# A change to a kernel

A Trainium2 kernel in raw Bass. Each change is traced through the code before it is run; then its result is given, and at the end why.

## The inputs

From the reference program:

~~~python
D_MODEL = 1024
BATCH = 1
SEQ = 256
DEPTH = 2
HEAD_DIM = 64
N_HEADS = D_MODEL // HEAD_DIM
N_HEADS_A = N_HEADS // 4
N_HEADS_B = N_HEADS // 4
N_HEADS_C = N_HEADS - N_HEADS_A - N_HEADS_B
WIDTH_A = N_HEADS_A * HEAD_DIM
WIDTH_B = N_HEADS_B * HEAD_DIM
WIDTH_C = N_HEADS_C * HEAD_DIM
DIFF_DIM = HEAD_DIM // 2
ROPE_THETA = 500000.0
ROPE_FRACTION = 4
Q_BLOCK = 128
MOBA_BLOCK = 256
MOBA_TOPK = 3
MOBA_Q_CHUNK = 32
DILATED_PATTERNS = ((128, 1), (512, 4), (2048, 16))
SW_BLOCK = 128
D_FF = ((8 * D_MODEL // 3 + 255) // 256) * 256
CONV_WIDTH = 3
EPS = 1e-6
NEG_INF = -1e30
DEPTH_2 = 1
SSM_WIDTH = D_MODEL // 2
SSM_GROUP = 16
SSM_GROUPS = SSM_WIDTH // SSM_GROUP
SSM_STATE = 64
DT_MIN = 1e-3
DT_MAX = 1e-1
ATTN_HEADS = 8
ATTN_KV_HEADS = 2
ATTN_WIDTH = ATTN_HEADS * HEAD_DIM
IDX_HEADS = 8
IDX_DIM = 32
TOPK_MAX = 256
ROPE_THETA_2 = 10000.0
NEG_BIG = -1e30
PEER_HEADS = 8
PEER_KEYS = 128
PEER_EXPERTS = PEER_KEYS * PEER_KEYS
PEER_KEY_DIM = 128
PEER_TOPK = 16
def setup_inputs(seed=0):
    out = dict(first_inputs(seed))
    for name, value in second_inputs(seed + 1).items():
        if name != "x":
            out[name + "_2"] = value
    return out
def setup_inputs(seed=0):
    import zlib
    import numpy as np
    out = dict(_drawn_inputs(seed))
    spreads = {}
    factors = {'a_re_2': 200.0,
     'norm_f_g_2': 22.961,
     'a_im_2': 32.4,
     'log_dt_2': 34.992,
     'b_re_2': 35.432,
     'b_im_2': 35.992,
     'c_re_2': 38.952,
     'c_im_2': 38.976}
    for name, (base, spread) in spreads.items():
        noise = np.random.default_rng([zlib.crc32(name.encode()), seed]).standard_normal(out[name].shape)
        drawn = base * np.exp(spread * noise) if base else spread * noise
        out[name] = __import__('jax').numpy.asarray(drawn.astype(out[name].dtype))
    for name, factor in factors.items():
        out[name] = (out[name] * factor).astype(out[name].dtype)
    return out
~~~

## The kernel

This version passes the check below. Parts that the changes do not touch are left out, as marked.

~~~python
import math
from contextlib import ExitStack
import numpy as np
import concourse.bass as bass
from concourse import mybir
F32 = mybir.dt.float32
F32R = mybir.dt.float32r
I32 = mybir.dt.int32
U32 = mybir.dt.uint32
BF16 = mybir.dt.bfloat16
ALU = mybir.AluOpType
ACTF = mybir.ActivationFunctionType
AX = mybir.AxisListType.X
EPS = 1e-6
NEG = -1e30
TAKEN = -3e38
# ... lines 17 to 25 left out
K_ID, K_IOTA, K_MC, K_MD, K_CA, K_SA, K_CI, K_SI, K_INV, K_T = 0, 128, 256, 768, 1280, 1344, 1408, 1440, 1472, 1484
# ... lines 27 to 38 left out
    def up(self, *events):
        self.n += self.step
        for ev in events:
            self.values[ev] = self.n
        return self.sem
# ... lines 44 to 46 left out
    def wait_ge(self, signal, *events):
        if not events:
            value = signal.n
        elif self.counting:
            value = 0
        else:
            value = max(signal.values[ev] for ev in events)
        if value > self.met.get(signal.name, 0):
            self.met[signal.name] = value
            self.e.wait_ge(signal.sem, value)
class Count:
    def then_inc(self, sem, n):
        return self
# ... lines 60 to 65 left out
def tcols(t):
    return slice(t * 128, (t + 1) * 128)
ALLC = slice(0, 256)
def program(nc, x_d, pos_d, consts_d, smalls_d, win_d, wout_d, wup_d, wdown_d, rows_d, wu_d, wqkv_d, wqk_d, wga_d, wsm_d,
            wglu_d, wsu_d, wau_d, wout2_d, wpq_d, keys_d, ut_d, vt_d, out_d, spill_d):
    with ExitStack() as ctx:
        def scoped(where, name, n, dt=F32):
            return where.enter_context(nc.sbuf_tensor(name, [128, n], dt))
# ... lines 74 to 83 left out
        tab_s = scoped(early, "tab", 8192)
# ... lines 85 to 100 left out
        gates = scoped(sc_2, "gates", 4096)[:, :].rearrange("p (t n) -> p t n", t=2)
        proj = scoped(sc_2, "proj", 2128)[:, :].rearrange("p (t n) -> p t n", t=2)
        uT = scoped(sc_2, "uT", 1024)[:, :].rearrange("p (i t) -> p i t", i=4)
        qT2 = scoped(sc_2, "qT2", 2304)[:, :].rearrange("p (k t) -> p k t", k=9)
        ssb = scoped(sc_2, "ssb", 2560)[:, :]
        BT = scoped(sc_2, "BT", 1024)[:, :].rearrange("p (j i s) -> p j i s", j=2, i=4)
        cw = scoped(sc_2, "cw", 1024)[:, :]
        gy = scoped(sc_2, "gy", 1024)[:, :].rearrange("p (i t) -> p i t", i=4)
        ssv = scoped(sc_2, "ssv", 1536)[:, :]
# ... lines 110 to 117 left out
        banks = [ctx.enter_context(nc.psum_tensor(f"bank{i}", [128, 512], F32)) for i in range(8)]
        def signal(name, step=1):
            return Signal(ctx.enter_context(nc.semaphore(name)), name, step)
        pe_out, act_out, dve_out, pool_out = [signal(n) for n in ("pe_out", "act_out", "dve_out", "pool_out")]
# ... lines 122 to 127 left out
        plan, first = [], {}
# ... lines 129 to 159 left out
        held, halves_of, before, halved = [], [], {}, {}
# ... lines 161 to 210 left out
        def unit_pair(i, k, kt, cols):
            return [w.rearrange("p (k c) -> p k c", k=kt)[:, k, cols] for w in (high_of(i), low_of(i))]
# ... lines 213 to 215 left out
        hTh = hh[:, :].rearrange("p (k t) -> p k t", k=8)
# ... lines 217 to 226 left out
        def con(c, n):
            return con_s[:, c - 128:c - 128 + n]
        def sml(c, n):
            return sml_s[:, c:c + n]
        def hT(k, cols):
            return hTh[:, k, cols], hTl[:, k, cols]
        iota = con(K_IOTA, 128)
        maskC = con(K_MC, 512).rearrange("p (t k) -> p t k", t=2)
# ... lines 235 to 254 left out
        m8 = stat(8)
# ... lines 256 to 272 left out
        for t in range(2):
            for h in range(4):
                o = 64 * (h % 2)
                maps1.append((t + 1, qkT[o:o + 64, 4 + h // 2, tcols(t)], qkT[o:o + 64, 6 + h // 2, 0:128 * t + 128],
                              [qkv[:, k, 1280 + 64 * h:1344 + 64 * h] for k in range(2)],
                              maskC[:, t, 0:128 * t + 128], 0.125, outs["B"][t], 256 * t + 64 * h, "B"))
        for t in range(2):
            for h in range(8):
                o = 64 * (h % 2)
                maps1.append((t + 1, qkT[o:o + 64, 8 + h // 2, tcols(t)], qkT[o:o + 64, 12 + h // 2, 0:128 * t + 128],
# ... lines 283 to 301 stand in the diff
        srcs2 = [proj[:, :, 128 * j:128 * j + 128] for j in range(4)]
        srcs2 += [kk_s.rearrange("p (t c) -> p t c", t=2)[:, :, 128 * j:128 * j + 128] for j in range(2)]
        srcs2 += [proj[:, :, 768 + 128 * j:896 + 128 * j] for j in range(2)]
        srcs2 += [ki_s.rearrange("p (t c) -> p t c", t=2)]
        maps2 = []
        for t in range(2):
# ... lines 308 to 321 left out
        S = RT(4096).rearrange("p (t n c) -> p t n c", t=2, n=16)
# ... lines 323 to 331 left out
        sel = RT(256).rearrange("p (a n) -> p a n", a=2)
# ... lines 333 to 344 left out
        bank_of = {}
        def ps(*item):
            return banks[bank_of[item]][:, :]
        def quad(bank, n=4):
# ... lines 349 to 358 left out
        def sp(q):
            for i in range(n_units):
# ... lines 361 to 363 left out
                elif j is not None:
                    q.wait_ge(used_by(j), ("used", j))
                q.e.dma_start(raw_of(i), plan[i][0]).then_inc(slot_in[slot[i]].up(("raw", i)), 16)
            for t in range(2):
                q.wait_ge(dve_out, ("fin", t))
                q.e.dma_start(out_d[tcols(t), :], x[:, t, :]).then_inc(out_sent.up(("out", t)), 16)
            q.wait_ge(out_sent, ("out", 0), ("out", 1))
        def pe(p):
            emptied = [None] * 8
            turn = [0]
            def rot(of=range(8)):
                turn[0] += 1
                return list(of)[turn[0] % len(of)]
            def claim(b):
                if emptied[b]:
                    p.wait_ge(emptied[b][0], *emptied[b][1:])
            def mm(out, pairs):
                for i, (l, r) in enumerate(pairs):
                    m = p.e.matmul(out, l, r, start=i == 0, stop=i == len(pairs) - 1)
                return m
            def mm3(out, lhs, rhs, start, stop, ready=None):
                n = len(lhs)
                for i in range(n):
                    if ready:
                        ready(i)
                    for j, (a, b) in enumerate(((0, 0), (0, 1), (1, 0))):
                        m = p.e.matmul(out, lhs[i][a], rhs[i][b], start=start and i == 0 and j == 0, stop=stop and i == n - 1 and j == 2)
                return m
            def unit(i):
                if plan[i][2]:
                    p.wait_ge(lo_out(i), ("lo", i))
                else:
                    p.wait_ge(slot_in[slot[i]], ("raw", i))
# ... lines 397 to 407 left out
            def by_tokens(tag, u0, n_slabs, cw, nu, kper, off, ready, empties, of=range(8), skew=(), between=None):
# ... lines 409 to 432 left out
            def by_features(tag, u0, n_slabs, kt, c2, off, ready, empties):
                for n in range(n_slabs):
                    i = u0 + n
                    unit(i)
                    for c in range(c2):
                        b = rot()
                        claim(b)
                        m = mm3(banks[b][:, 0:256], [unit_pair(i, k, kt, tcols(c)) for k in range(kt)],
                                [hT(off + k, ALLC) for k in range(kt)], True, True, ready)
                        bank_of[tag, c2 * n + c] = b
                        emptied[b] = empties(c2 * n + c)
                        m.then_inc(pe_out.up(("mm", tag, c2 * n + c), ("used", i) if c == c2 - 1 else None), 1)
            def run(gen):
                for _ in gen:
                    pass
# ... lines 448 to 451 left out
            def scores(tag, maps, i, ready):
                nk, qT, kT = maps[i][0:3]
# ... lines 454 to 466 left out
            def weighted(tag, maps, buf, i):
                nk, v, ob, oc = maps[i][0], maps[i][3], maps[i][6], maps[i][7]
# ... lines 469 to 475 left out
            for L in range(DEPTH):
# ... lines 477 to 528 left out
                for f in range(NTILE):
                    b = rot()
                    claim(b)
                    for half in range(2):
# ... lines 533 to 536 left out
                        m.then_inc(pe_out.up(("used", i), ("up", L, f, half)), 1)
# ... lines 538 to 540 left out
                for f, t in down_order:
# ... lines 542 to 544 left out
                    for n in range(2):
# ... lines 546 to 548 left out
                        p.wait_ge(pool_out, ("y", L, f))
                        m = mm3(banks[b][:, :], [(yTh[:, f, tcols(t)], yTl[:, f, tcols(t)])], [unit_pair(i, 0, 1, slice(n * 512, (n + 1) * 512))],
                                f == 0, f == NTILE - 1)
                        if f == NTILE - 1:
                            bank_of["down", L, t, n] = b
                            emptied[b] = (dve_out, ("xd", L, t, n))
                            m.then_inc(pe_out.up(("down", L, t, n), ("used", i) if t and n else None), 1)
                        elif t and n:
                            m.then_inc(pe_out.up(("used", i)), 1)
# ... lines 558 to 561 left out
            for j in range(2):
                b = rot()
                claim(b)
                p.wait_ge(dve_out, "Br")
                for i in range(4):
                    m = p.e.transpose(banks[b][:, i * 128:(i + 1) * 128], Br[j][:, 4 * i:4 * i + 4, :].rearrange("p n c -> p (n c)"), ids[:, :])
# ... lines 568 to 577 stand in the diff
                b = 4 + n % 2
                claim(b)
                o = 32 * (n % 4)
                p.wait_ge(dve_out, ("BT", 0), ("ev", "u", 2))
                p.wait_ge(act_out, ("BT", 1), ("ev", "u", 3))
                for j in range(2):
                    m = mm(banks[b][:, 256 * j:256 * j + 256], [(BT[o:o + 32, j, n // 4, :], uT[o:o + 32, n // 4, :])])
                m.then_inc(pe_out.up(("bu", n)), 1)
                bank_of["bu", n] = b
                emptied[b] = (dve_out, ("prod", n))
            def state_out(n):
                yb = 6 + n // 4 % 2
                o = 32 * (n % 4)
# ... lines 591 to 616 stand in the diff
                        m = p.e.transpose(banks[b][:, s * 256 + t * 128:s * 256 + t * 128 + 128], srcs2[j + s][:, t, :], ids[:, :])
# ... lines 618 to 638 stand in the diff
                if c < 16:
                    scores("d", maps2, c, sel_ready)
                if 0 <= c - 2 < 16:
# ... lines 642 to 647 stand in the diff
            run(by_tokens("wau", first["wau"], 2, 512, 2, 2, 0, ready_tokens("ya"), lambda n, t: (dve_out, ("ga", n, t))))
            turned("me", gates, 8, (0, 1), lambda t: (dve_out, ("me", 1, 1)))
            run(by_tokens("wout2", first["wout2"], 2, 512, 4, 2, 0, ready_tokens("me"), lambda n, t: (dve_out, ("xa", 2, t, n)), skew=(0, 1)))
            turned(("f", 2), gates[:, :, 1024:2048], 8, (0, 1), lambda t: (dve_out, ("nrm", ("f", 2), t)))
            by_features("pq", first["wpq"], 16, 8, 1, 0, ready_both(("f", 2)), lambda c: (act_out if c % 2 else dve_out, ("ev", "pq", c)))
            u = first["keys"]
            for t in range(2):
                for n in range(0, 16, 4):
# ... lines 656 to 663 left out
                    m.then_inc(pe_out.up(("S", t, n), *([("used", u), ("used", u + 1)] if t and n == 12 else [])), 1)
                    bank_of["S", t, n] = b
                    emptied[b] = (act_out if n // 4 % 2 else dve_out, ("S", t, n))
            def hidden(j):
# ... lines 668 to 671 left out
                m.then_inc(pe_out.up(("used", i), ("hid", j)), 1)
                emptied[b] = (dve_out, ("HG", j)) if gated_before(j) else (act_out, ("H", j))
            def sel_turned(t):
# ... lines 675 to 679 left out
                m.then_inc(pe_out.up(("sel", t)), 1)
# ... lines 681 to 691 left out
            def down(js):
                for t in range(2):
                    for j in js:
# ... lines 695 to 698 left out
                        for n in range(2):
# ... lines 700 to 704 left out
                            if t and n:
                                m.then_inc(pe_out.up(("used", i), ("V", j), ("Vend", t) if j == 127 else None), 1)
# ... lines 707 to 717 left out
        def act(a):
# ... lines 719 to 722 left out
            def stream(i):
                while at[0] <= until[i]:
                    u = at[0]
                    at[0] += 1
                    if plan[u][2]:
                        a.wait_ge(slot_in[slot[u]], ("raw", u))
                        if halves_of[u] is not None:
                            a.wait_ge(pe_out, ("used", halves_of[u]))
                        a.e.activation(high_of(u), raw_of(u), ACTF.Copy).then_inc(act_hi.up(("hi", u)), 1)
            def do(out, src, f, ev, **kw):
                a.e.activation(out, src, f, **kw).then_inc(act_out.up(ev), 1)
# ... lines 734 to 755 left out
            def exps(tag, maps, buf, i):
                nk, scale = maps[i][0], maps[i][5]
# ... lines 758 to 762 left out
            def weights_copied(tag, maps, buf, i):
                nk = maps[i][0]
# ... lines 765 to 781 left out
            for L in range(DEPTH):
# ... lines 783 to 816 left out
                def y_high(f):
                    a.wait_ge(pool_out, ("ym", L, f))
                    do(yTh[:, f, :], cb[f % 4][0], ACTF.Copy, ("yh", L, f))
                for f in range(NTILE):
                    stream(first["wup", L] + 2 * f)
                    stream(first["wup", L] + 2 * f + 1)
                    if f >= 4:
                        a.wait_ge(pool_out, ("y", L, f - 4))
# ... lines 825 to 827 left out
                        do(cb[f % 4][half], ps("up", L, f)[:, 256 * half:256 * half + 256], ACTF.Identity, ("c", L, f, half), scale=col[:, 2:3], bias=col[:, 3:4])
# ... lines 829 to 848 left out
            a.wait_ge(pe_out, ("used", first["wdown", 1] + NTILE - 1))
            a.e.dma_start(ssb[:, 0:1024], wsm_d[:, 0:1024]).then_inc(wsb_in.up("wsb"), 16)
# ... lines 851 to 854 left out
            for c in range(4):
                if c % 2:
                    a.wait_ge(pe_out, ("mm", "u", c))
# ... lines 858 to 861 left out
            def projections():
                for n in range(2):
                    for h in range(4):
                        if h == 3:
                            for t in range(2):
                                a.wait_ge(pe_out, ("mm", "wqkv", n, t))
                                do(proj[:, t, n * 512:(n + 1) * 512], ps("wqkv", n, t), ACTF.Copy, ("ev", "wqkv", n, t))
                        stream(first["wqkv"] + 4 * n + h)
                        yield
                for t in range(2):
                    a.wait_ge(pe_out, ("mm", "wqk", 0, t))
                    do(proj[:, t, 1024:1064], ps("wqk", 0, t)[:, 0:40], ACTF.Copy, ("ev", "wqk", 0, t))
                stream(first["wqk"])
                yield
                for n in range(4):
                    for h in range(4):
                        if h == 3:
                            for t in range(2):
                                a.wait_ge(pe_out, ("mm", "wga", n, t))
# ... lines 881 to 923 stand in the diff
            turned("me", (0, 1), 2)
            for h in range(4):
                stream(first["wout2"] + h)
            stream_to_norm(("f", 2), first["wout2"] + 4, first["row", "f", 2], gates[:, :, 1024:2048], ("xa", 2))
            a.wait_ge(dve_out, ("nrm", ("f", 2), 1))
            a.e.dma_start(spill_d, xs[:, :]).then_inc(spilled.up("spill"), 16)
            for c in range(16):
                if c % 2:
                    a.wait_ge(pe_out, ("mm", "pq", c))
# ... lines 933 to 937 left out
                    do(S[:, t, n:n + 4, :], quad(ps("S", t, n)), ACTF.Copy, ("S", t, n))
# ... lines 939 to 978 left out
        def dve(v):
            at = [0]
            def stream(i):
                while at[0] <= until[i]:
                    u = at[0]
                    at[0] += 1
                    if plan[u][2] and lower[u] == "d":
                        v.wait_ge(act_hi, ("hi", u))
                        v.e.tensor_tensor(low_of(u), raw_of(u), high_of(u).bitcast(F32), ALU.subtract).then_inc(dve_lo.up(("lo", u)), 1)
            def tt(out, a, b, op, ev=None, alone=False):
                if not alone:
                    v.wait_ge(dve_out)
                v.e.tensor_tensor(out, a, b, op).then_inc(dve_out.up(ev), 1)
            def ts(out, a, s1, s2, op0, op1, ev=None):
                v.wait_ge(dve_out)
                if op1 is None:
                    v.e.tensor_scalar(out, a, s1, None, op0).then_inc(dve_out.up(ev), 1)
                else:
                    v.e.tensor_scalar(out, a, s1, s2, op0, op1).then_inc(dve_out.up(ev), 1)
            def stt(out, a, s, b, op0, op1, ev=None):
                v.wait_ge(dve_out)
                v.e.scalar_tensor_tensor(out, a, s, b, op0, op1).then_inc(dve_out.up(ev), 1)
            def copy(out, a, ev=None, alone=False):
                if not alone:
                    v.wait_ge(dve_out)
                v.e.tensor_copy(out, a).then_inc(dve_out.up(ev), 1)
# ... lines 1005 to 1007 left out
            def reduce_sum(out, a):
                v.wait_ge(dve_out)
                v.e.tensor_reduce(out, a, AX, ALU.add).then_inc(dve_out.up(), 1)
# ... lines 1011 to 1022 left out
            def halves_low(k0, n, cols, src, hi, ev):
                v.wait_ge(act_out, hi)
                tt(hTl[:, k0:k0 + n, cols], src, hTh[:, k0:k0 + n, cols].bitcast(F32), ALU.subtract, ev, alone=True)
# ... lines 1026 to 1120 left out
            def rope(u, half, cos, sin, tmp, ev):
                n = 2 * u.shape[2] * half
                per = tmp[0].shape[1] // n
                ts4 = [tmp[i // per][:, i % per * n:(i % per + 1) * n].rearrange("p (t u f) -> p t u f", t=2, u=u.shape[2]) for i in range(4)]
                x1, x2 = u[:, :, :, 0:half], u[:, :, :, half:2 * half]
                cb_ = cos.unsqueeze(2).broadcast_to([128, 2, u.shape[2], half])
                sb_ = sin.unsqueeze(2).broadcast_to([128, 2, u.shape[2], half])
                tt(ts4[0], x1, cb_, ALU.mult)
                tt(ts4[1], x2, sb_, ALU.mult, alone=True)
                tt(ts4[2], x2, cb_, ALU.mult, alone=True)
                tt(ts4[3], x1, sb_, ALU.mult, alone=True)
                tt(x1, ts4[0], ts4[1], ALU.subtract)
                tt(x2, ts4[2], ts4[3], ALU.add, ev)
            def masked(tag, maps, buf, i):
                nk, mask, scale, b = maps[i][0], maps[i][4], maps[i][5], i % 2
# ... lines 1136 to 1140 left out
            def weights_copied(tag, maps, buf, i):
                nk = maps[i][0]
# ... lines 1143 to 1176 left out
            for L in range(DEPTH):
# ... lines 1178 to 1224 left out
                for k in range(24):
                    if k == 0 and L:
                        v.wait_ge(pe_out, ("mm", ("win", L), 0, 0))
                        copy(qkv[:, 0, 0:512], ps(("win", L), 0, 0), ("ev", "win", L, 0, 0), alone=True)
                        turned(("n", 1), (1,), 2)
                    elif k == 0 or k % 4 == 3 and k > 3:
                        v.wait_ge(pe_out, ("mm", ("win", L), k // 4, 0))
# ... lines 1232 to 1254 left out
                        bank = ps("up", L, f)[:, 256 * half:256 * half + 256]
# ... lines 1256 to 1259 left out
                for f, t in down_order:
# ... lines 1261 to 1264 left out
                    if f == NTILE - 1:
# ... lines 1266 to 1268 left out
                        if L:
# ... lines 1270 to 1272 left out
                            v.e.tensor_tensor(mix[:, t, :], x[:, t, :], raw_of(row), ALU.mult
                                              ).then_inc(dve_out.up(("xg", t), ("used", row) if t else None), 1)
                            mean("g", t, False)
                            v.wait_ge(pool_out, ("rs", "g", t))
# ... lines 1277 to 1279 left out
                            v.wait_ge(pool_out, ("rs", ("n", 2), t))
# ... lines 1281 to 1283 left out
                            v.e.scalar_tensor_tensor(hn2[:, t, :], mix[:, t, :], sqg[:, t:t + 1], raw_of(row2), ALU.mult, ALU.mult
                                                     ).then_inc(dve_out.up(("nrm", ("n", 2), t), ("used", row2) if t else None), 1)
# ... lines 1286 to 1295 left out
            krb = kr.unsqueeze(2).broadcast_to([128, 16, 32])
            kib = ki.unsqueeze(2).broadcast_to([128, 16, 32])
            v.wait_ge(wsb_in, "wsb")
            tt(Br[0], Bb[0], krb, ALU.mult)
            tt(tmpb, Bb[1], kib, ALU.mult)
            tt(Br[0], Br[0], tmpb, ALU.subtract)
            tt(Br[1], Bb[1], krb, ALU.mult)
# ... lines 1303 to 1308 stand in the diff
                    v.wait_ge(pe_out, ("mm", "u", c))
                    copy(uT[:, c, :], ps("u", c)[:, 0:256], ("ev", "u", c), alone=True)
                stream(first["wu"] + c)
            v.wait_ge(pe_out, ("BT", 0))
            copy(BT[:, 0], quad(ps("BT", 0)), ("BT", 0), alone=True)
            fill = [first["wqkv"]]
            def projections(n):
                for _ in range(n):
                    stream(fill[0])
                    fill[0] += 1
            def skipped(n):
# ... lines 1320 to 1407 stand in the diff
                    v.wait_ge(act_out, ("ex", "d", 8 * t + 7))
                    reciprocal(r, den[:, 8 * t:8 * t + 8])
                    v.wait_ge(pe_out, ("pv", "d", 8 * t + 7))
# ... lines 1411 to 1417 stand in the diff
                if c % 2 == 0:
                    v.wait_ge(pe_out, ("mm", "pq", c))
                    copy(pqT[:, c, :], ps("pq", c)[:, 0:256], ("ev", "pq", c), alone=True)
                stream(first["wpq"] + c)
            for t in range(2):
                for n in (0, 8):
                    v.wait_ge(pe_out, ("S", t, n))
                    copy(S[:, t, n:n + 4, :], quad(ps("S", t, n)), ("S", t, n), alone=True)
            stream(first["keys"])
            stream(first["keys"] + 1)
            def top16(values, index, s_, ev=None):
                v.wait_ge(dve_out)
                v.e.max(values[:, 0:8], s_).then_inc(dve_out.up(), 1)
                v.wait_ge(dve_out)
                v.e.max_index(index[:, 0:8], values[:, 0:8], s_).then_inc(dve_out.up(), 1)
                v.wait_ge(dve_out)
                v.e.match_replace(s_, values[:, 0:8], s_, TAKEN).then_inc(dve_out.up(), 1)
                v.wait_ge(dve_out)
                v.e.max(values[:, 8:16], s_).then_inc(dve_out.up(), 1)
                v.wait_ge(dve_out)
                v.e.max_index(index[:, 8:16], values[:, 8:16], s_).then_inc(dve_out.up(), 1)
            def routing(t):
# ... lines 1440 to 1449 left out
                if t:
                    v.wait_ge(pe_out, ("sel", t - 1))
# ... lines 1452 to 1471 left out
            def sel_turned(t):
                bank = banks[2 + t]
                v.wait_ge(pe_out, ("sel", t))
# ... lines 1475 to 1538 left out
        def pool(g):
            at = [0]
            def stream(i):
                while at[0] <= until[i]:
                    u = at[0]
                    at[0] += 1
                    if plan[u][2] and lower[u] == "p":
                        g.wait_ge(act_hi, ("hi", u))
                        g.e.tensor_tensor(low_of(u), raw_of(u), high_of(u).bitcast(F32), ALU.subtract).then_inc(pool_lo.up(("lo", u)), 1)
            def tt(out, a, b, op, ev=None, alone=False):
                if not alone:
                    g.wait_ge(pool_out)
                g.e.tensor_tensor(out, a, b, op).then_inc(pool_out.up(ev), 1)
# ... lines 1552 to 1564 left out
            def rope(u, half, cos, sin, tmp, ev):
# ... lines 1566 to 1577 left out
            g.e.memset(neghalf, -0.5).then_inc(pool_out.up("neghalf"), 1)
# ... lines 1579 to 1581 left out
            for L in range(DEPTH):
# ... lines 1583 to 1588 left out
                for k in range(24):
                    stream(first["win", L] + k)
                    if k == 11:
                        g.wait_ge(dve_out, ("ev", "win", L, 2, 0), ("rope", L, 0))
# ... lines 1593 to 1628 left out
            fill = [first["wqkv"]]
            def projections(n):
                for _ in range(n):
                    stream(fill[0])
                    fill[0] += 1
            for n in range(16):
                cs = tab_s[:, :].rearrange("p (a n t) -> p a n t", a=2, n=16)[:, :, n, :]
# ... lines 1636 to 1651 stand in the diff
            for i in range(4):
                stream(first["wsu"] + i)
            for i in range(4):
                stream(first["wau"] + i)
            for h in range(4):
                stream(first["wout2"] + h)
# ... lines 1658 to 1670 left out
        for engine in (pe, sp, act, dve, pool):
# ... lines 1672 to 1676 left out
        def _(e):
            sp(Engine(e, False))
        @block.scalar
        def _(e):
            act(Engine(e, False))
        @block.vector
        def _(e):
            dve(Engine(e, False))
        @block.tensor
        def _(e):
            pe(Engine(e, False))
        @block.gpsimd
        def _(e):
# ... lines 1690 to 1709 left out
    for rot, o in ((8, 0), (16, 4)):
# ... lines 1711 to 1719 left out
def layout(i):
# ... lines 1721 to 1737 left out
    w_in = np.asarray(i["w_in"])
    a["win"] = np.stack([slabs(w_in[l], 512) for l in range(DEPTH)])
    a["wout"] = np.stack([slabs(np.asarray(i["w_out"])[l], 512) for l in range(DEPTH)])
    up = np.asarray(i["w_up"]).reshape(DEPTH, 8, 128, 2, NTILE, 128)
# ... lines 1742 to 1789 left out
~~~

## The check

Each version is built for the chip and then run in the instruction-level simulator with its race detector on. The run must end, and the outputs must be finite and agree with the reference within bounds. A version can fail by a data race, a semaphore race, a deadlock, NaN or inf, wrong values, a read of memory that it has not written, or a refusal by the build. The simulator fills memory that was never written with NaN and refuses most reads of bytes that still belong to an earlier tile.

## Change 1, to the kernel above

~~~diff
--- before.py
+++ after.py
@@ -283,19 +283,29 @@
                               [qkv[:, k, 2560 + 64 * h:2624 + 64 * h] for k in range(2)],
                               maskD[:, t, 0:128 * t + 128], 0.125, outs["C"][t], 64 * h, "C"))
         att2 = tab_s[:, 0:3072]
-        kk_s, ki_s = tab_s[:, 3072:3584], tab_s[:, 3584:3840]
-        rel = [tab_s[:, 4992 + 256 * j:5248 + 256 * j] for j in range(4)]
-        sc = [tab_s[:, 6016 + 256 * t:6272 + 256 * t] for t in range(2)]
-        mask2 = [tab_s[:, 6528 + 256 * t:6784 + 256 * t] for t in range(2)]
-        ya = tab_s[:, 7040:8064].rearrange("p (t n) -> p t n", t=2)
-        gt2 = ssb[:, 0:512]
+        kk_s, ki_s = tab_s[:, 4096:4608], tab_s[:, 4608:4864]
+        rel = [tab_s[:, 4864:5888].rearrange("p (h s) -> p h s", h=8), tab_s[:, 0:2048].rearrange("p (h s) -> p h s", h=8)]
+        sc = [tab_s[:, 5888 + 256 * t:6144 + 256 * t] for t in range(2)]
+        mask2 = [tab_s[:, 6400 + 256 * t:6656 + 256 * t] for t in range(2)]
+        ya = tab_s[:, 3072:4096].rearrange("p (t n) -> p t n", t=2)
+        ropeQ_tmp = [gates[:, 0, 1024:1664], gates[:, 1, 1024:1664], tab_s[:, 0:640], tab_s[:, 4096:4736]]
+        ropeI_tmp = [gates[:, 0, 1664:1952], gates[:, 1, 1664:1952], tab_s[:, 640:928], tab_s[:, 4736:5024]]
+        FILL = [2, 2, 2, 2, 2, 2, 1, 2, 1, 1, 2, 1, 1, 2, 1, 1]
+        assert sum(FILL) == 25
+        N_ROPE, N_REL = 5, 8
+        Q_TURNS = {7: (8, 6), 8: (0, 2), 9: (4, )}
+        CHOICE = {9: 3, 10: 3, 11: 3, 12: 3, 13: 3, 14: 4, 15: 4}
+        idx_of = [(0, (0, 1, 2, 3)), (0, (4, 5, 6, 7))] + [(1, (h, h + 1)) for h in (0, 2, 4, 6)]
+        IDX = {9: (0, 1), 10: (2, 3), 11: (4, 5)}
+        C_GLU, C_WSU = (4, 5), (9, 11, 13, 15)
+        gt2 = ssb[:, 0:1024].rearrange("p (c t) -> p c t", c=4)
         Bb = [ssb[:, 512 * j:512 * j + 512].rearrange("p (n c) -> p n c", n=16) for j in range(2)]
         Br = [ssb[:, 1024 + 512 * j:1536 + 512 * j].rearrange("p (n c) -> p n c", n=16) for j in range(2)]
         tmpb = ssb[:, 2048:2560].rearrange("p (n c) -> p n c", n=16)
         Cr, nCi = cw[:, 0:512], cw[:, 512:1024]
-        prod = [ssb[:, 1024 * j:1024 * j + 1024].rearrange("p (a b t) -> p a b t", a=2, b=2) for j in range(2)]
-        w_in, z, *states = [a.rearrange("p (a t) -> p a t", a=2) for a in
-                            [ssb[:, 2048:2560]] + [ssv[:, 512 * j:512 * j + 512] for j in range(3)]]
+        nCr = gy[:, 2:4, :].rearrange("p i t -> p (i t)")
+        prod, *turned_z = [a.rearrange("p (a b t) -> p a b t", a=2, b=2) for a in (ssb[:, 0:1024], ssb[:, 1024:2048], ssv[:, 512:1536])]
+        w_in, z = [a.rearrange("p (a t) -> p a t", a=2) for a in (ssb[:, 2048:2560], ssv[:, 0:512])]
         dsk = sml(S_DSK, 4)
         kk2 = kk_s.rearrange("p (t h r d) -> p t h r d", t=2, h=2, r=2)
         ki4 = ki_s.rearrange("p (t r d) -> p t r d", t=2, r=4)
@@ -568,10 +578,11 @@
                 m.then_inc(pe_out.up(("BT", j)), 1)
                 bank_of["BT", j] = b
                 emptied[b] = (act_out if j else dve_out, ("BT", j))
-            low, high = (0, 1, 2, 3), (4, 5, 6, 7)
+            low, side = [0, 1, 2, 3], (2, 3)
             def projections():
                 yield from by_tokens("wqkv", first["wqkv"], 2, 512, 4, 2, 0, ready_tokens(("n", 2)), lambda n, t: (act_out, ("ev", "wqkv", n, t)), of=low)
                 yield from by_tokens("wqk", first["wqk"], 1, 40, 1, 8, 0, ready_tokens(("n", 2)), lambda n, t: (act_out, ("ev", "wqk", n, t)), of=low)
+                low[:] = [0, 1]
                 yield from by_tokens("wga", first["wga"], 4, 512, 4, 2, 0, ready_tokens(("n", 2)), lambda n, t: (act_out, ("ev", "wga", n, t)), of=low)
             fill = projections()
             def state_in(n):
@@ -591,26 +602,19 @@
                 if n % 4 == 0:
                     claim(yb)
                 p.wait_ge(dve_out, "nCi")
-                p.wait_ge(pool_out, ("state", n))
-                for j, l in enumerate((Cr, nCi)):
-                    m = p.e.matmul(banks[yb][o:o + 32, 0:256], l[:, 32 * n:32 * n + 32], states[n % 2][:, j, :], start=j == 0, stop=j == 1, tile_position=(0, o))
+                p.wait_ge(pool_out, ("prod", n))
+                tz = turned_z[n % 2]
+                for j, (l, s) in enumerate(((Cr, tz[:, 0, 0, :]), (nCr, tz[:, 1, 1, :]), (nCi, tz[:, 0, 1, :]), (nCi, tz[:, 1, 0, :]))):
+                    m = p.e.matmul(banks[yb][o:o + 32, 0:256], l[:, 32 * n:32 * n + 32], s, start=j == 0, stop=j == 3, tile_position=(0, o))
                 m.then_inc(pe_out.up(("ys", n)), 1)
                 bank_of["ys", n // 4] = yb
                 emptied[yb] = (dve_out, ("gy", n // 4))
-            state_in(0)
-            for n in range(16):
-                if n + 1 < 16:
-                    state_in(n + 1)
-                if n:
-                    state_out(n - 1)
-                next(fill)
-            state_out(15)
-            for _ in range(4):
-                next(fill)
-            for j in (8, 6, 0, 2, 4):
-                b = rot(high)
+            def queries_turned(j):
+                b = rot(side)
                 claim(b)
-                p.wait_ge(dve_out, "dup")
+                p.wait_ge(act_out, "dup")
+                p.wait_ge(dve_out, "ropeQ")
+                p.wait_ge(pool_out, "ropeI")
                 ns = min(2, 9 - j)
                 for s in range(ns):
                     for t in range(2):
@@ -618,21 +622,42 @@
                 m.then_inc(pe_out.up(("qT2", j)), 1)
                 bank_of["qT2", j] = b
                 emptied[b] = (act_out, ("qT2", j))
-            def chosen(t):
-                for h in range(8):
-                    b = rot(high)
-                    claim(b)
+            def index_scores(i):
+                t, hs = idx_of[i]
+                nk = 128 * t + 128
+                b = rot(side)
+                claim(b)
+                p.wait_ge(act_out, ("qT2", 6), ("qT2", 8))
+                for s, h in enumerate(hs):
                     o = 32 * (h % 4)
-                    p.wait_ge(act_out, ("qT2", 6))
-                    mm(banks[b][:, 0:128 * t + 128], [(qT2[o:o + 32, 6 + h // 4, tcols(t)], qT2[o:o + 32, 8, 0:128 * t + 128])]
-                       ).then_inc(pe_out.up(("idx", t, h)), 1)
-                    bank_of["idx", t, h] = b
-                    emptied[b] = (act_out, ("rel", t, h))
-            chosen(0)
+                    m = mm(banks[b][:, nk * s:nk * s + nk], [(qT2[o:o + 32, 6 + h // 4, tcols(t)], qT2[o:o + 32, 8, 0:nk])])
+                m.then_inc(pe_out.up(("idx", i)), 1)
+                bank_of["idx", i] = b
+                emptied[b] = (act_out, ("rel", i))
+            state_in(0)
+            for n in range(16):
+                if n + 1 < 16:
+                    state_in(n + 1)
+                if n:
+                    state_out(n - 1)
+                for j in Q_TURNS.get(n, ()):
+                    queries_turned(j)
+                for i in IDX.get(n, ()):
+                    index_scores(i)
+                for _ in range(FILL[n]):
+                    next(fill)
             run(fill)
-            by_features("glu", first["wglu"], 2, 4, 2, 0, lambda k: p.wait_ge(dve_out, ("gyl", k)), lambda c: (dve_out, ("glu", c)))
-            chosen(1)
-            run(by_tokens("wsu", first["wsu"], 2, 512, 2, 2, 4, lambda t, k: p.wait_ge(dve_out, ("ysl", k)), lambda n, t: (dve_out, ("gs", n, t))))
+            state_out(15)
+            def glu(n):
+                i, b = first["wglu"] + n, 6 + n
+                unit(i)
+                claim(b)
+                for c in range(2):
+                    m = mm3(banks[b][:, 256 * c:256 * c + 256], [unit_pair(i, k, 4, tcols(c)) for k in range(4)],
+                            [hT(k, ALLC) for k in range(4)], True, True, lambda k: p.wait_ge(dve_out, "gyl"))
+                m.then_inc(pe_out.up(("used", i), ("glu", n)), 1)
+                emptied[b] = (dve_out, ("glu", n))
+            up = by_tokens("wsu", first["wsu"], 2, 512, 2, 2, 4, lambda t, k: p.wait_ge(dve_out, ("ysl", k // 2)), lambda n, t: (dve_out, ("gs", n, t)), of=(6, 7))
             def sel_ready(i):
                 p.wait_ge(act_out, ("qT2", 4))
             for c in range(20):
@@ -642,6 +667,11 @@
                     weights_turned("d", maps2, att2, c - 2)
                 if 0 <= c - 4 < 16:
                     weighted("d", maps2, att2, c - 4)
+                if c in C_GLU:
+                    glu(C_GLU.index(c))
+                if c in C_WSU:
+                    next(up)
+            run(up)
             for t in range(2):
                 emptied[4 + t] = (dve_out, ("ya", t))
             turned("ya", ya, 4, (0, 1), lambda t: (dve_out, ("ya", t)))
@@ -881,43 +911,53 @@
                                 do(gates[:, t, n * 512:(n + 1) * 512], ps("wga", n, t), ACTF.Sigmoid, ("ev", "wga", n, t))
                         stream(first["wga"] + 4 * n + h)
                         yield
-            fill = projections()
-            for n in range(16):
-                next(fill)
-            a.wait_ge(dve_out, ("gy", 3))
-            do(gy, gy, ACTF.Gelu_apprx_tanh, "gelu")
-            for _ in range(4):
-                next(fill)
-            for j in (8, 6, 0, 2, 4):
+            def queries_turned(j):
                 ns = min(2, 9 - j)
                 a.wait_ge(pe_out, ("qT2", j))
                 do(qT2[:, j:j + ns, :], ps("qT2", j)[:, 0:256 * ns].rearrange("p (s t) -> p s t", s=ns), ACTF.Copy, ("qT2", j))
-            def chosen(t):
-                for h in range(8):
-                    a.wait_ge(pe_out, ("idx", t, h))
-                    if 8 * t + h >= 4:
-                        a.wait_ge(dve_out, ("rel", *divmod(8 * t + h - 4, 8)))
-                    do(rel[h % 4][:, 0:128 * t + 128], ps("idx", t, h)[:, 0:128 * t + 128], ACTF.Relu, ("rel", t, h))
-            chosen(0)
+            def index_scores(i):
+                t, hs = idx_of[i]
+                nk = 128 * t + 128
+                a.wait_ge(pe_out, ("idx", i))
+                a.wait_ge(pool_out, ("prod", N_REL))
+                do(rel[t][:, hs[0]:hs[0] + len(hs), 0:nk], ps("idx", i)[:, 0:nk * len(hs)].rearrange("p (h s) -> p h s", h=len(hs)), ACTF.Relu, ("rel", i))
+            fill = projections()
+            for n in range(16):
+                if n == N_ROPE + 1:
+                    a.wait_ge(dve_out, "ropeQ")
+                    a.wait_ge(pool_out, "ropeI")
+                    for t in range(2):
+                        do(ki4[:, t], proj[:, t, 1024:1056].unsqueeze(1).broadcast_to([128, 4, 32]), ACTF.Copy, None)
+                    for t in range(2):
+                        kv = proj[:, t, 512:640].rearrange("p (h d) -> p h d", h=2)
+                        for r in range(2):
+                            do(kk2[:, t, :, r, :], kv, ACTF.Copy, "dup")
+                for j in Q_TURNS.get(n, ()):
+                    queries_turned(j)
+                for i in IDX.get(n, ()):
+                    index_scores(i)
+                for _ in range(FILL[n]):
+                    next(fill)
             for _ in fill:
                 pass
-            for i in range(4):
-                do(hTh[:, i, :], gy[:, i, :], ACTF.Copy, ("gyh", i))
-            for n in range(2):
-                for c in (2 * n, 2 * n + 1):
-                    a.wait_ge(pe_out, ("mm", "glu", c))
-                    do(ps("glu", c)[:, 0:256], ps("glu", c)[:, 0:256], ACTF.Sigmoid, ("glu", c))
-                    a.wait_ge(dve_out, ("glu", c))
-                    do(hTh[:, 4 + c, :], gt2[:, 256 * (c % 2):256 * (c % 2) + 256], ACTF.Copy, ("ysh", c))
-                stream(first["wglu"] + n)
-            chosen(1)
-            for i in range(4):
-                stream(first["wsu"] + i)
+            a.wait_ge(dve_out, ("gy", 3))
+            do(gy, gy, ACTF.Gelu_apprx_tanh, "gelu")
+            do(hTh[:, 0:4, :], gy, ACTF.Copy, "gyh")
             for c in range(18):
                 if c < 16:
                     exps("d", maps2, att2, c)
                 if 0 <= c - 2 < 16:
                     weights_copied("d", maps2, att2, c - 2)
+                if c == C_GLU[1] + 1:
+                    for n in range(2):
+                        a.wait_ge(pe_out, ("glu", n))
+                        do(banks[6 + n][:, :], banks[6 + n][:, :], ACTF.Sigmoid, ("glu", n))
+                        stream(first["wglu"] + n)
+                    for n in range(2):
+                        a.wait_ge(dve_out, ("glu", n))
+                        do(hTh[:, 4 + 2 * n:6 + 2 * n, :], gt2[:, 2 * n:2 * n + 2, :], ACTF.Copy, ("ysh", n))
+                if c - 1 in C_WSU:
+                    stream(first["wsu"] + C_WSU.index(c - 1))
             turned("ya", (0, 1), 1)
             for i in range(4):
                 stream(first["wau"] + i)
@@ -1303,6 +1343,7 @@
             tt(tmpb, Bb[0], kib, ALU.mult)
             tt(Br[1], Br[1], tmpb, ALU.add, "Br")
             v.wait_ge(wsc_in, "wsc")
+            ts(nCr, Cr, -1.0, None, ALU.mult, None)
             ts(nCi, nCi, -1.0, None, ALU.mult, None, "nCi")
             for c in range(4):
                 if c % 2 == 0:
@@ -1320,88 +1361,92 @@
                 i = n // 4
                 v.wait_ge(pe_out, ("ys", n))
                 stt(gy[:, i, :], uT[:, i, :], dsk[:, i:i + 1], ps("ys", i)[:, 0:256], ALU.mult, ALU.add, ("gy", i))
+            def chosen():
+                for t in range(2):
+                    s_, m_ = sc[t][:, 0:128 * t + 128], mask2[t][:, 0:128 * t + 128]
+                    for i, (t_, hs) in enumerate(idx_of):
+                        if t_ != t:
+                            continue
+                        v.wait_ge(act_out, ("rel", i))
+                        for h in hs:
+                            r, wcol = rel[t][:, h, 0:128 * t + 128], proj[:, t, 1056 + h:1057 + h]
+                            if h == 0:
+                                ts(s_, r, wcol, None, ALU.mult, None)
+                            else:
+                                stt(s_, r, wcol, s_, ALU.mult, ALU.add)
+                            if h % 2:
+                                yield
+                    stt(s_, s_, 0.0625, maskC[:, t, 0:128 * t + 128], ALU.mult, ALU.add)
+                    for r in range(8):
+                        v.wait_ge(dve_out)
+                        v.e.max(m8, s_).then_inc(dve_out.up(), 1)
+                        v.wait_ge(dve_out)
+                        v.e.match_replace(s_, m8, s_, TAKEN).then_inc(dve_out.up(), 1)
+                        yield
+                    ts(m_, s_, -2e38, NEG, ALU.is_gt, ALU.mult)
+                    tt(m_, m_, maskC[:, t, 0:128 * t + 128], ALU.add, ("sel", t))
+            choice = chosen()
             for n in range(16):
                 cs = tab_s[:, :].rearrange("p (a n t) -> p a n t", a=2, n=16)[:, :, n, :]
                 csb = cs.unsqueeze(1).broadcast_to([128, 2, 2, 256])
                 bv = ps("bu", n)[:, :].rearrange("p (a t) -> p a t", a=2)
                 v.wait_ge(pe_out, ("bu", n))
                 v.wait_ge(act_out, ("tab", 1), ("BT", 1))
-                tt(prod[0], bv.unsqueeze(2).broadcast_to([128, 2, 2, 256]), csb, ALU.mult, ("prod", n))
+                tt(prod, bv.unsqueeze(2).broadcast_to([128, 2, 2, 256]), csb, ALU.mult, ("prod", n))
                 v.wait_ge(dve_out)
-                tt(w_in[:, 0, :], prod[0][:, 0, 0, :], prod[0][:, 1, 1, :], ALU.add, ("w", n, 0), alone=True)
-                tt(w_in[:, 1, :], prod[0][:, 1, 0, :], prod[0][:, 0, 1, :], ALU.subtract, ("w", n, 1), alone=True)
+                tt(w_in[:, 0, :], prod[:, 0, 0, :], prod[:, 1, 1, :], ALU.add, ("w", n, 0), alone=True)
+                tt(w_in[:, 1, :], prod[:, 1, 0, :], prod[:, 0, 1, :], ALU.subtract, ("w", n, 1), alone=True)
                 if n:
                     v.wait_ge(pool_out, ("prod", n - 1))
                 for j in range(2):
                     v.wait_ge(dve_out, ("w", n, j))
                     v.e.tensor_tensor_scan(z[:, j, :], rr[:, n:n + 1].broadcast_to([128, 256]), w_in[:, j, :], 0.0, ALU.mult, ALU.add
                                            ).then_inc(dve_out.up(("z", n)), 1)
-                if n % 4 == 0 and n:
-                    skipped(n - 1)
-                projections(1)
+                if n % 4 == 1 and n > 1:
+                    skipped(n - 2)
+                if n == N_ROPE:
+                    cosA = con(K_CA, 64).rearrange("p (t f) -> p t f", t=2)
+                    sinA = con(K_SA, 64).rearrange("p (t f) -> p t f", t=2)
+                    v.wait_ge(act_out, ("ev", "wqkv", 1, 1))
+                    rope(proj[:, :, 0:640].rearrange("p t (u d) -> p t u d", d=64), 32, cosA, sinA, ropeQ_tmp, "ropeQ")
+                for _ in range(CHOICE.get(n, 0)):
+                    next(choice)
+                projections(FILL[n])
             skipped(15)
-            cosA = con(K_CA, 64).rearrange("p (t f) -> p t f", t=2)
-            sinA = con(K_SA, 64).rearrange("p (t f) -> p t f", t=2)
-            v.wait_ge(pool_out, ("state", 15))
-            v.wait_ge(act_out, ("ev", "wqk", 0, 1))
-            rope(proj[:, :, 0:640].rearrange("p t (u d) -> p t u d", d=64), 32, cosA, sinA, [tab_s[:, 0:2560]], "ropeQ")
-            v.wait_ge(pool_out, "ropeI")
-            for t in range(2):
-                copy(ki4[:, t], proj[:, t, 1024:1056].unsqueeze(1).broadcast_to([128, 4, 32]))
-            for t in range(2):
-                kv = proj[:, t, 512:640].rearrange("p (h d) -> p h d", h=2)
-                for r in range(2):
-                    copy(kk2[:, t, :, r, :], kv, "dup")
-            projections(4)
-            def chosen(t):
-                s_, m_ = sc[t][:, 0:128 * t + 128], mask2[t][:, 0:128 * t + 128]
-                for h in range(8):
-                    r = rel[h % 4][:, 0:128 * t + 128]
-                    wcol = proj[:, t, 1056 + h:1057 + h]
-                    v.wait_ge(act_out, ("rel", t, h))
-                    if h == 0:
-                        ts(s_, r, wcol, None, ALU.mult, None, ("rel", t, h))
-                    else:
-                        stt(s_, r, wcol, s_, ALU.mult, ALU.add, ("rel", t, h))
-                stt(s_, s_, 0.0625, maskC[:, t, 0:128 * t + 128], ALU.mult, ALU.add)
-                for r in range(8):
-                    v.wait_ge(dve_out)
-                    v.e.max(m8, s_).then_inc(dve_out.up(), 1)
-                    v.wait_ge(dve_out)
-                    v.e.match_replace(s_, m8, s_, TAKEN).then_inc(dve_out.up(), 1)
-                ts(m_, s_, -2e38, NEG, ALU.is_gt, ALU.mult)
-                tt(m_, m_, maskC[:, t, 0:128 * t + 128], ALU.add, ("sel", t))
-            chosen(0)
+            def gated_slab(tag, which, n):
+                for t in range(2):
+                    sl = gates[:, t, which * 1024 + n * 512:which * 1024 + (n + 1) * 512]
+                    v.wait_ge(pe_out, ("mm", tag, n, t))
+                    tt(sl, ps(tag, n, t)[:, :], sl, ALU.mult, ("ga" if which else "gs", n, t))
+                    if which:
+                        s0 = gates[:, t, n * 512:(n + 1) * 512]
+                        tt(s0, s0, sl, ALU.add, ("me", n, t))
             projections(first["wglu"] - fill[0])
             v.wait_ge(act_out, "gelu")
-            for i in range(4):
-                halves_low(i, 1, ALLC, gy[:, i:i + 1, :], ("gyh", i), ("gyl", i))
-            for n in range(2):
-                for c in (2 * n, 2 * n + 1):
-                    tmp = gt2[:, 256 * (c % 2):256 * (c % 2) + 256]
-                    v.wait_ge(act_out, ("glu", c))
-                    tt(tmp, gy[:, c, :], ps("glu", c)[:, 0:256], ALU.mult, ("glu", c))
-                    halves_low(4 + c, 1, ALLC, tmp.unsqueeze(1), ("ysh", c), ("ysl", c))
-                stream(first["wglu"] + n)
-            chosen(1)
-            def gated(tag, which):
-                for n in range(2):
-                    for h in range(2):
-                        if h == 1:
-                            for t in range(2):
-                                sl = gates[:, t, which * 1024 + n * 512:which * 1024 + (n + 1) * 512]
-                                v.wait_ge(pe_out, ("mm", tag, n, t))
-                                tt(sl, ps(tag, n, t)[:, :], sl, ALU.mult, ("ga" if which else "gs", n, t))
-                                if which:
-                                    s0 = gates[:, t, n * 512:(n + 1) * 512]
-                                    tt(s0, s0, sl, ALU.add, ("me", n, t))
-                        stream(first[tag] + 2 * n + h)
-            gated("wsu", 0)
             for c in range(20):
+                if c == 8:
+                    for _ in choice:
+                        pass
                 if c < 16:
                     masked("d", maps2, att2, c)
                 if 0 <= c - 2 < 16:
                     weights_copied("d", maps2, att2, c - 2)
+                if c == 1:
+                    halves_low(0, 4, ALLC, gy, "gyh", "gyl")
+                if c < 8:
+                    next(choice, None)
+                if c == C_GLU[1] + 1:
+                    for n in range(2):
+                        v.wait_ge(act_out, ("glu", n))
+                        tt(gt2[:, 2 * n:2 * n + 2, :], gy[:, 2 * n:2 * n + 2, :], banks[6 + n][:, :].rearrange("p (c t) -> p c t", c=2), ALU.mult, ("glu", n))
+                        stream(first["wglu"] + n)
+                if c == C_GLU[1] + 2:
+                    for n in range(2):
+                        halves_low(4 + 2 * n, 2, ALLC, gt2[:, 2 * n:2 * n + 2, :], ("ysh", n), ("ysl", n))
+                if c in (C_WSU[1] + 2, C_WSU[3] + 2):
+                    gated_slab("wsu", 0, (c - C_WSU[1]) // 4)
+                if c - 1 in C_WSU:
+                    stream(first["wsu"] + C_WSU.index(c - 1))
                 if c - 4 in (7, 15):
                     t = (c - 4) // 8
                     r = rden[:, 8 * t:8 * t + 8]
@@ -1411,7 +1456,10 @@
                     tt(ya[:, t, :].rearrange("p (h d) -> p h d", h=8), banks[4 + t][:, :].rearrange("p (h d) -> p h d", h=8),
                        r.unsqueeze(2).broadcast_to([128, 8, 64]), ALU.mult, ("ya", t))
             turned("ya", (0, 1), 1)
-            gated("wau", 1)
+            for n in range(2):
+                stream(first["wau"] + 2 * n)
+                gated_slab("wau", 1, n)
+                stream(first["wau"] + 2 * n + 1)
             turned("me", (0, 1), 2)
             to_norm(("f", 2), "wout2", first["wout2"], first["row", "f", 2], gates[:, :, 1024:2048], ("xa", 2))
             for c in range(16):
@@ -1636,16 +1684,15 @@
                 csb = cs.unsqueeze(1).broadcast_to([128, 2, 2, 256])
                 g.wait_ge(dve_out, ("z", n))
                 g.wait_ge(act_out, ("tab", 1), ("BT", 1))
-                tt(prod[1], z.unsqueeze(2).broadcast_to([128, 2, 2, 256]), csb, ALU.mult, ("prod", n))
                 if n >= 2:
                     g.wait_ge(pe_out, ("ys", n - 2))
-                tt(states[n % 2][:, 0, :], prod[1][:, 0, 0, :], prod[1][:, 1, 1, :], ALU.subtract)
-                tt(states[n % 2][:, 1, :], prod[1][:, 0, 1, :], prod[1][:, 1, 0, :], ALU.add, ("state", n), alone=True)
-                projections(1)
-            cosI = con(K_CI, 32).rearrange("p (t f) -> p t f", t=2)
-            sinI = con(K_SI, 32).rearrange("p (t f) -> p t f", t=2)
-            g.wait_ge(act_out, ("ev", "wqk", 0, 1))
-            rope(proj[:, :, 768:1056].rearrange("p t (u d) -> p t u d", d=32), 16, cosI, sinI, [tab_s[:, 3840:4992]], "ropeI")
+                tt(turned_z[n % 2], z.unsqueeze(2).broadcast_to([128, 2, 2, 256]), csb, ALU.mult, ("prod", n))
+                if n == N_ROPE:
+                    cosI = con(K_CI, 32).rearrange("p (t f) -> p t f", t=2)
+                    sinI = con(K_SI, 32).rearrange("p (t f) -> p t f", t=2)
+                    g.wait_ge(act_out, ("ev", "wqk", 0, 1))
+                    rope(proj[:, :, 768:1056].rearrange("p t (u d) -> p t u d", d=32), 16, cosI, sinI, ropeI_tmp, "ropeI")
+                projections(FILL[n])
             projections(first["wglu"] - fill[0])
             for i in range(2):
                 stream(first["wglu"] + i)
~~~

### Trace

1. Hunks in order.
 - Layout: `kk_s`, `ki_s`, `rel`, `sc`, `mask2`, `ya` move inside `tab_s`; rope scratch goes partly into `gates`; `nCr` sits in `gy[:, 2:4]`; `turned_z` replaces `states`; `gt2` grows to `ssb[:, 0:1024]`; schedule lists appear.
 - PE: `low` shrinks to banks 0,1 before wga, `side` is 2,3; `state_out` has four matmuls; query turns and index scores move into the n loop; glu and wsu move into the attention loop on banks 6,7.
 - ACT: the `dup` copies arrive; `rel` is written in groups; gelu moves to the end of the projections; glu sigmoids cover whole banks.
 - DVE: `nCr`, a `chosen` generator, rope at n=5, gating inside the c loop.
 - Pool: writes `turned_z`, rope at n=5, no state additions.

2. `FILL`: 12 over the first six, then 1+2+1+1+2+1+1+2+1+1 = 13, total 25. ACT yields 8 (wqkv) + 1 (wqk) + 16 (wga) = 25, so the counts agree.

3. State arithmetic. `z.unsqueeze(2)` times `csb` gives `tz[:, zi, ci, :]`. The old output was Cr(p00 − p11) + nCi(p01 + p10). The new pairs are (Cr, p00), (nCr, p11), (nCi, p01), (nCi, p10). These are equal.

4. Is `nCr` overwritten while still in use? Columns 0:256 are in `gy[:, 2]` and serve n=0..7; `skipped(11)` overwrites them at n=13 after `ys` 11. Columns 256:512 serve n=8..15; `skipped(15)` waits for `ys` 15. The first read waits for "nCi", a later increment on the same DVE counter. Closed.

5. `turned_z[n % 2]`: Pool waits for `("ys", n - 2)` before the write, and PE waits for `("prod", n)`. `turned_z[0]` at ssb 1024:2048 replaces Br, whose transposes finish before DVE passes BT 0 and BT 1. `z` is rewritten only after `("prod", n - 1)`. Closed.

6. Table bytes. Entry n occupies 256n and 4096+256n.
 - The rope scratch 0:928 and 4096:5024 covers entries 0..3. DVE at n=5 has waited for Pool prod 4, and Pool waited for z 5, so those reads are over.
 - The scratch in `gates` columns 1024:1952 is written by wga slabs 2 and 3 only after ACT's n=6 waits for "ropeQ" and "ropeI".
 - `rel[0]` is entries 3..6 and `rel[1]` entries 0..7. ACT waits for `("prod", N_REL)` = 8, and prod 8 follows z 8, so both readers are past them.
 - `sc` is entries 7 and 8, `mask2` entries 9 and 10. `sc[0]` is first written after rel 0; `mask2[0]` falls in the 13th `next`, at n=13, when prod 12 is complete.

7. Does `rel[1]` collide with `att2` (0:3072)? `CHOICE` sums to 23. Steps 1..4 read rel[0], 5..12 are rounds, 13..16 read rel[1] (n=13 and n=14), 17..24 are rounds. The remaining `next(choice, None)` calls touch `sc[1]`, `m8` and `mask2[1]`. DVE is therefore done with rel[1] before `masked` 0. Closed. The `next(choice, None)` at c=1 completes mask2[1], ahead of map 8.

8. Rope shapes: n = 2·10·32 = 640, `per` = 1; n = 2·9·16 = 288, `per` = 1. Each scratch piece has that width. Pool's rope body is left out.

9. Can the new waits form a cycle? PE at n=7 waits for "dup"; ACT issues it at n=6 after the ropes; DVE's n=5 rope needs `bu` 5, issued by PE at n=4, and `ev wqkv 1 1`, ACT's eighth fill, at n=3. At n=9 DVE takes three choice steps needing rel 0 and rel 1; PE issues idx 0,1 at n=9 ahead of its fills, needing state 8 and the copies of turns 8 and 6. ACT copies in PE's order, so each `side` claim meets its increment. No cycle in the printed lines.

10. Index banks: 4 × 128 or 2 × 256 columns fill exactly 512 fp32. The matmuls `qT2[o:o + 32, ...]` start at partitions 0, 32, 64, 96, so four different row tiles write one bank. Formerly each head took its own bank. The Trainium skill's PSUM page says different row tiles cannot access one bank at the same time, and that such writes in one quadrant raise a collision; the groups carry no wait between them. Whether the simulator reports this within one engine's queue is not shown by the code. The hazard remains open.

11. Attention-loop additions. `glu(n)` claims bank 6+n, emptied by gy 2 or gy 3; its two 256-column groups run one after the other, so the second start clears bits but not finished data. ACT reads after `("glu", n)`, and DVE multiplies after ACT's event. `gt2` reuses `prod`, which only DVE reads. The wsu gating at c=13 and c=17 gives slabs (13−11)//4 = 0 and (17−11)//4 = 1. Closed.

12. ACT at the end of the projections:
 `a.wait_ge(dve_out, ("gy", 3))`
 `do(gy, gy, ACTF.Gelu_apprx_tanh, "gelu")`
 `do(hTh[:, 0:4, :], gy, ACTF.Copy, "gyh")`
 The second instruction reads all 1024 columns that the first writes. Does `do` wait? Its body is only `a.e.activation(out, src, f, **kw).then_inc(act_out.up(ev), 1)`. Nothing waits on `act_out` between them. The preceding wait, gy 3, is satisfied before the gelu.

13. Was that ordered earlier? The old code had the remaining fills, the query turns and `chosen(0)` in between. ACT's wait for `("idx", 0, h)` followed a PE instruction that had waited for `act_out` at qT2 6, a value above "gelu". That chain proved gelu complete before the first `gyh`. The diff moves the turns and scores ahead of gelu, so the chain no longer passes over it.

14. Does ACT's queue order replace it? The Trainium skill's VectorE page warns that the drain does not make a same-engine read-after-write safe; it includes a ScalarE accumulator result read stale by the next operation, with a semaphore as a remedy. DVE here follows that discipline: `tt` and `copy` call `v.wait_ge(dve_out)` unless marked `alone`. ACT has no equivalent here, so the gelu write and the copy's read of `gy` are ordered by nothing but issue. DVE's "gelu" wait protects only DVE.

15. Two other ACT self-dependences: the `dup` copies read `proj` after both rope waits; the sigmoids over banks 6 and 7 are followed by copies of `gt2`, gated by DVE's `("glu", n)`. Both close. Only `gy` lacks an edge.

16. Weighing. Arithmetic, table reuse and the schedule close. The missing edge from gelu to `gyh` is present on every schedule, and the race detector should report it as unordered access to `gy`. The shared index bank across row tiles is a second, less certain hazard, met earlier, and it falls in the same class. The forecast is a data race.

Verdict before the run: it fails with a data race (chance of passing: 24 in 100).

### Result

The version failed with a data race.

~~~text
PsumBankConflict: PSUM bank conflict (core 0): PE WRITE(bank2) and the earlier PE WRITE(bank2) both use PSUM bank 2, partitions 0-31, and nothing orders them: the earlier instruction is PE instruction #4313 and engine PE is only synchronized with PE instructions through #4290. PSUM collision: two Tensor Engine matmuls from different row tiles (stationary operands at SBUF partitions 0 and 32, tiling mode 32x128) write the same PSUM bank quadrant (partitions 0-127 and 0-127) without ordering. The PE array runs different row tiles of one tiling mode concurrently; on trn2 this is NRT error 1004 (PSUM_COLLISION) at 4 or more fp32 columns per matmul and silently wrong sums at 1-2 columns.
Prior Instruction I-12906 :  PE Matmult wait:S[act_out]>=396 out=[dt.float32@bank2_set:[[512, 128], [1, 128]]] in=[dt.float32@qT2_set+2048:[[2304, 32], [1, 128]], dt.float32@qT2_set+1536:[[2304, 32], [1, 128]]] start_tensor_calc=True stop_tensor_calc=True tile_size=(32, 128) tile_position=(0, 0) 
Current Instruction I-12907 :  PE Matmult out=[dt.float32@bank2_set+128:[[512, 128], [1, 128]]] in=[dt.float32@qT2_set+75776:[[2304, 32], [1, 128]], dt.float32@qT2_set+75264:[[2304, 32], [1, 128]]] start_tensor_calc=True stop_tensor_calc=True tile_size=(32, 128) tile_position=(32, 0) 
~~~

## Trying a fix

Step 10 found this: I-12906 and I-12907 are the matmuls of heads 0 and 1 in `index_scores`, row tiles 0 and 32, both into bank 2. Each later head needs a wait on its predecessor. Step 12's gelu-to-`gyh` gap is the same missing own-engine wait, mended too.

~~~diff
--- before.py
+++ after.py
@@ -631,4 +631,7 @@
                 for s, h in enumerate(hs):
                     o = 32 * (h % 4)
+                    if s:
+                        m.then_inc(pe_out.up(), 1)
+                        p.wait_ge(pe_out)
                     m = mm(banks[b][:, nk * s:nk * s + nk], [(qT2[o:o + 32, 6 + h // 4, tcols(t)], qT2[o:o + 32, 8, 0:nk])])
                 m.then_inc(pe_out.up(("idx", i)), 1)
@@ -943,4 +946,5 @@
             a.wait_ge(dve_out, ("gy", 3))
             do(gy, gy, ACTF.Gelu_apprx_tanh, "gelu")
+            a.wait_ge(act_out, "gelu")
             do(hTh[:, 0:4, :], gy, ACTF.Copy, "gyh")
             for c in range(18):
~~~

Every matmul in a shared index bank now waits for the completion of the one before, so no two row tiles overlap there, and the copy follows a completed gelu. The extra `pe_out` increments are counted by `up()` in both passes, and each wait names only increments already issued, so no cycle arises. The remaining risk is another reused `tab_s` or `gates` region, or a left-out body such as Pool's `rope`, that the early stop hid. Chance of passing: 77 in 100.

The patched version passed the check.

The run confirms that with both hunks the check passes; the version was not run on a chip. The waits in `index_scores` cure the conflict: in each group every head after the first changes row tile, so no wait is superfluous. They give up the overlap of those matmuls on the PE array, while the grouping of heads in a bank stays. The `gelu` wait was not tested alone, so its need is not proven by the run.

## Why change 1 failed

The deciding rule is in the message and on the Trainium skill's PSUM page: different row tiles may not write one bank × quadrant concurrently, and disjoint columns do not help. Before the change each head took its own bank, and any reuse of a bank passed `claim(b)`. The grouped version claims once per group, which leaves its heads unordered. The fault is real on the chip: both sources give an error at 4 or more columns, and each head here writes at least 128.

The trace in hindsight. The forecast was right, but it rested on another cause. Step 16 says "the race detector should report it as unordered access to `gy`"; the report was a PsumBankConflict on bank 2. Step 16 also calls the shared bank "less certain", yet the pair is unordered on every schedule. Step 10 had the real cause and left it open. Its "four different row tiles write one bank" holds only for the t = 0 groups; each t = 1 group, (h, h + 1), puts two row tiles in a bank, which is the same fault. The result settles its doubt: the check does report one engine's own queue.

The missing edge of steps 12 to 14 is closed in the patched version, which adds `a.wait_ge(act_out, "gelu")`.

To carry over. When small-K matmuls are packed into one PSUM bank, check that all unsynchronized writers of one tiling mode in a bank × quadrant share a row tile (the operands' start partition); disjoint columns are not enough.
